# Software-pipelining the value products of both attention branches by one step on the tensor engine, with the matching order of PSUM reads on the scalar engine

A Trainium2 kernel in raw Bass, reviewed for correctness before it was run.

## The reference

~~~python
import math
import jax, jax.numpy as jnp
from jax import lax
import numpy as np
D_MODEL = 1024
BATCH = 1
SEQ = 512
DEPTH = 1
CHUNK = 64
Q_BLOCK = 128
EPS = 1e-6
NEG_INF = -1e30
MLA_HEADS = 8
MLA_Q_RANK = 384
MLA_KV_RANK = 256
MLA_NOPE_DIM = 64
MLA_ROPE_DIM = 32
MLA_V_DIM = 64
ROPE_BASE = 10000.0
SWA_Q_HEADS = 16
SWA_KV_HEADS = 2
SWA_GROUP = SWA_Q_HEADS // SWA_KV_HEADS
SWA_HEAD_DIM = 64
SWA_WINDOW = 128
SWA_WINDOW_CHUNKS = SWA_WINDOW // CHUNK
REL_BUCKETS = 32
REL_MAX_DIST = 128
D_FF = 2816
N_BRANCHES = 2
IN_SIZES = (MLA_Q_RANK, MLA_KV_RANK, MLA_ROPE_DIM,
            SWA_Q_HEADS * SWA_HEAD_DIM, SWA_KV_HEADS * SWA_HEAD_DIM, SWA_KV_HEADS * SWA_HEAD_DIM)
D_IN = sum(IN_SIZES)
IN_SPLIT_POINTS = tuple(int(s) for s in np.cumsum(IN_SIZES)[:-1])
MLA_OUT = MLA_HEADS * MLA_V_DIM
SWA_OUT = SWA_Q_HEADS * SWA_HEAD_DIM
kernel_name = "chunk_causal_hybrid_mla_swa_block"
def rms_norm(x, g):
    xf = x.astype(jnp.float32)
    y = xf * lax.rsqrt(jnp.mean(xf * xf, axis=-1, keepdims=True) + EPS)
    return (y * g.astype(jnp.float32)).astype(x.dtype)
def swiglu(x, w1, w3, w2):
    return (jax.nn.silu(x @ w1) * (x @ w3)) @ w2
def rope_tables(seq_len):
    inv_freq = ROPE_BASE ** (-jnp.arange(0, MLA_ROPE_DIM, 2, dtype=jnp.float32) / MLA_ROPE_DIM)
    ang = jnp.arange(seq_len, dtype=jnp.float32)[:, None] * inv_freq[None, :]
    return jnp.cos(ang), jnp.sin(ang)
def apply_rope(x, cos, sin):
    xf = x.astype(jnp.float32)
    x1, x2 = jnp.split(xf, 2, axis=-1)
    out = jnp.concatenate([x1 * cos - x2 * sin, x2 * cos + x1 * sin], axis=-1)
    return out.astype(x.dtype)
def t5_bucket(n):
    half = REL_BUCKETS // 2
    max_exact = half // 2
    ret = jnp.where(n < 0, half, 0)
    n = jnp.abs(n)
    large = max_exact + (jnp.log(jnp.maximum(n, 1).astype(jnp.float32) / max_exact)
                         / math.log(REL_MAX_DIST / max_exact) * (half - max_exact)).astype(jnp.int32)
    large = jnp.minimum(large, half - 1)
    return ret + jnp.where(n < max_exact, n, large)
def band_rel_bias(rel_table):
    qi = jnp.arange(CHUNK, dtype=jnp.int32)[:, None]
    kk = jnp.arange(SWA_WINDOW_CHUNKS * CHUNK, dtype=jnp.int32)[None, :]
    dist = qi + (SWA_WINDOW_CHUNKS - 1) * CHUNK - kk
    bias = rel_table[t5_bucket(dist)]
    return jnp.transpose(bias, (2, 0, 1)).astype(jnp.float32)
def mla_attention(c_q, c_kv, k_pe, cos, sin, q_norm, w_uq, kv_norm, w_ukv):
    B, S, _ = c_q.shape
    q = (rms_norm(c_q, q_norm) @ w_uq).reshape(B, S, MLA_HEADS, MLA_NOPE_DIM + MLA_ROPE_DIM)
    q_nope, q_pe = q[..., :MLA_NOPE_DIM], q[..., MLA_NOPE_DIM:]
    kv = (rms_norm(c_kv, kv_norm) @ w_ukv).reshape(B, S, MLA_HEADS, MLA_NOPE_DIM + MLA_V_DIM)
    k_nope, v = kv[..., :MLA_NOPE_DIM], kv[..., MLA_NOPE_DIM:]
    q_pe = apply_rope(q_pe, cos[:, None, :], sin[:, None, :])
    k_pe = apply_rope(k_pe, cos, sin)
    scale = (MLA_NOPE_DIM + MLA_ROPE_DIM) ** -0.5
    outs = []
    for i in range(S // Q_BLOCK):
        q0, q1 = i * Q_BLOCK, (i + 1) * Q_BLOCK
        logits = (jnp.einsum('bqhd,bkhd->bhqk', q_nope[:, q0:q1], k_nope[:, :q1])
                  + jnp.einsum('bqhr,bkr->bhqk', q_pe[:, q0:q1], k_pe[:, :q1]))
        logits = logits.astype(jnp.float32) * scale
        q_chunk = jnp.arange(q0, q1) // CHUNK
        k_chunk = jnp.arange(q1) // CHUNK
        mask = k_chunk[None, :] <= q_chunk[:, None]
        logits = jnp.where(mask[None, None], logits, NEG_INF)
        p = jax.nn.softmax(logits, axis=-1).astype(v.dtype)
        outs.append(jnp.einsum('bhqk,bkhd->bqhd', p, v[:, :q1]))
    return jnp.concatenate(outs, axis=1).reshape(B, S, MLA_OUT)
def swa_attention(q, k, v, rel_bias, sinks):
    B, S, _ = q.shape
    n_chunks = S // CHUNK
    W = SWA_WINDOW_CHUNKS
    q = q.reshape(B, n_chunks, CHUNK, SWA_KV_HEADS, SWA_GROUP, SWA_HEAD_DIM)
    def band(t):
        t = t.reshape(B, n_chunks, CHUNK, SWA_KV_HEADS, SWA_HEAD_DIM)
        tp = jnp.pad(t, ((0, 0), (W - 1, 0), (0, 0), (0, 0), (0, 0)))
        return jnp.concatenate([tp[:, j:j + n_chunks] for j in range(W)], axis=2)
    kb, vb = band(k), band(v)
    logits = jnp.einsum('bcqhgd,bckhd->bchgqk', q, kb).astype(jnp.float32) * (SWA_HEAD_DIM ** -0.5)
    logits = logits + rel_bias.reshape(SWA_KV_HEADS, SWA_GROUP, CHUNK, W * CHUNK)
    key_chunk = (jnp.arange(n_chunks)[:, None]
                 + (jnp.arange(W * CHUNK) // CHUNK)[None, :] - (W - 1))
    valid = key_chunk >= 0
    logits = jnp.where(valid[None, :, None, None, None, :], logits, NEG_INF)
    sink = sinks.astype(jnp.float32).reshape(SWA_KV_HEADS, SWA_GROUP)[None, None, :, :, None, None]
    m = jnp.maximum(jnp.max(logits, axis=-1, keepdims=True), sink)
    p = jnp.exp(logits - m)
    denom = jnp.sum(p, axis=-1, keepdims=True) + jnp.exp(sink - m)
    p = (p / denom).astype(vb.dtype)
    o = jnp.einsum('bchgqk,bckhd->bcqhgd', p, vb)
    return o.reshape(B, S, SWA_OUT)
def setup_inputs(seed: int = 0) -> dict:
    key = jax.random.key(seed)
    ks = jax.random.split(key, 24)
    def dense(k, fan_in, fan_out):
        return jax.random.normal(k, (DEPTH, fan_in, fan_out), jnp.float32) * fan_in ** -0.5
    def gain(k, dim):
        return 1.0 + 0.01 * jax.random.normal(k, (DEPTH, dim), jnp.float32)
    return {
        "x": jax.random.normal(ks[0], (BATCH, SEQ, D_MODEL), jnp.float32),
        "ffn1_norm": gain(ks[1], D_MODEL),
        "ffn1_w1": dense(ks[2], D_MODEL, D_FF),
        "ffn1_w3": dense(ks[3], D_MODEL, D_FF),
        "ffn1_w2": dense(ks[4], D_FF, D_MODEL),
        "mix_norm": gain(ks[5], D_MODEL),
        "w_in": dense(ks[6], D_MODEL, D_IN),
        "mla_q_norm": gain(ks[7], MLA_Q_RANK),
        "mla_w_uq": dense(ks[8], MLA_Q_RANK, MLA_HEADS * (MLA_NOPE_DIM + MLA_ROPE_DIM)),
        "mla_kv_norm": gain(ks[9], MLA_KV_RANK),
        "mla_w_ukv": dense(ks[10], MLA_KV_RANK, MLA_HEADS * (MLA_NOPE_DIM + MLA_V_DIM)),
        "rel_table": 0.5 * jax.random.normal(ks[11], (REL_BUCKETS, SWA_Q_HEADS), jnp.float32),
        "swa_sinks": 0.5 * jax.random.normal(ks[12], (DEPTH, SWA_Q_HEADS), jnp.float32),
        "w_gate": dense(ks[13], D_MODEL, N_BRANCHES * D_MODEL),
        "w_o_mla": dense(ks[14], MLA_OUT, D_MODEL),
        "w_o_swa": dense(ks[15], SWA_OUT, D_MODEL),
        "w_out": dense(ks[16], D_MODEL, D_MODEL),
        "ffn2_norm": gain(ks[17], D_MODEL),
        "ffn2_w1": dense(ks[18], D_MODEL, D_FF),
        "ffn2_w3": dense(ks[19], D_MODEL, D_FF),
        "ffn2_w2": dense(ks[20], D_FF, D_MODEL),
        "final_norm": 1.0 + 0.01 * jax.random.normal(ks[21], (D_MODEL,), jnp.float32),
    }
def reference(x, ffn1_norm, ffn1_w1, ffn1_w3, ffn1_w2, mix_norm, w_in, mla_q_norm, mla_w_uq,
              mla_kv_norm, mla_w_ukv, rel_table, swa_sinks, w_gate, w_o_mla, w_o_swa, w_out,
              ffn2_norm, ffn2_w1, ffn2_w3, ffn2_w2, final_norm):
    S = x.shape[1]
    rel_bias = band_rel_bias(rel_table)
    cos, sin = rope_tables(S)
    for l in range(DEPTH):
        x = x + 0.5 * swiglu(rms_norm(x, ffn1_norm[l]), ffn1_w1[l], ffn1_w3[l], ffn1_w2[l])
        h = rms_norm(x, mix_norm[l])
        proj = h @ w_in[l]
        c_q, c_kv, k_pe, q_s, k_s, v_s = jnp.split(proj, IN_SPLIT_POINTS, axis=-1)
        y_mla = mla_attention(c_q, c_kv, k_pe, cos, sin, mla_q_norm[l], mla_w_uq[l],
                              mla_kv_norm[l], mla_w_ukv[l]) @ w_o_mla[l]
        y_swa = swa_attention(q_s, k_s, v_s, rel_bias, swa_sinks[l]) @ w_o_swa[l]
        g_mla, g_swa = jnp.split(jax.nn.sigmoid(h @ w_gate[l]), N_BRANCHES, axis=-1)
        x = x + (g_mla * y_mla + g_swa * y_swa) @ w_out[l]
        x = x + 0.5 * swiglu(rms_norm(x, ffn2_norm[l]), ffn2_w1[l], ffn2_w3[l], ffn2_w2[l])
    return rms_norm(x, final_norm)
_drawn_inputs = setup_inputs
def setup_inputs(seed=0):
    import zlib
    import numpy as np
    out = dict(_drawn_inputs(seed))
    spreads = {}
    factors = {'ffn1_norm': 8.0,
     'mix_norm': 8.0,
     'mla_q_norm': 22.916,
     'mla_kv_norm': 25.453,
     'swa_sinks': 8.0,
     'ffn2_norm': 47.033,
     'final_norm': 30.078,
     'rel_table': 3.924}
    for name, (base, spread) in spreads.items():
        noise = np.random.default_rng([zlib.crc32(name.encode()), seed]).standard_normal(out[name].shape)
        drawn = base * np.exp(spread * noise) if base else spread * noise
        out[name] = __import__('jax').numpy.asarray(drawn.astype(out[name].dtype))
    for name, factor in factors.items():
        out[name] = (out[name] * factor).astype(out[name].dtype)
    return out
~~~

## The kernel before

This version passed the check below.

Parts that the change does not touch are left out, as marked.

~~~python
import concourse.bass as bass
from concourse import mybir
from contextlib import ExitStack
import numpy as np
D, S, FF = 1024, 512, 2816
P = 128
KD = D // P
EPS = 1e-6
CHUNK = 64
NC = S // CHUNK
TT = S // P
NEG = -1e30
QR, KVR, ROPE, NOPE, VD = 384, 256, 32, 64, 64
MH = 8
SH, SKV, SD = 16, 2, 64
SG = SH // SKV
BUCKETS, MAX_DIST = 32, 128
BAND = 2 * CHUNK
NDIST = BAND + CHUNK - 1
PARTS = (8, 8, 6)
UNIT = 8 * P
STAGED, SPLIT = 4, 2
U_KS, U_VS, U_QS, U_LAT, U_KPE, U_UK, U_UV, U_UQ, U_GATE, U_OA, U_OB, U_OUT, U_MIX = (
    0, 1, 2, 10, 15, 16, 17, 18, 21, 37, 41, 49, 57)
G_QS, G_LAT, G_SUM, G_SPREAD, G_KPE, G_UK, G_UV, G_UQ, G_GATE, G_OA, G_OB, G_OUT, G_MIX = (
    2, (10, 11, 12, 14, 16), {"kv": 13, "q": 18}, {"kv": 15, "q": 23}, 17, 19, 24, 28, 36, 52, 60, 68, 76)
FFN_UNITS = 2 * sum(PARTS) + KD * len(PARTS)
MIX_U = MIX_G = FFN_UNITS
FFN2_U, FFN2_G = MIX_U + U_MIX, MIX_G + G_MIX
UNITS = FFN2_U + FFN_UNITS
W_STEPS, M_STEPS = NC * 2, MH * TT
STEPS = W_STEPS + M_STEPS
def fillers():
# ... lines 34 to 45 left out
    plan = [pieces[:2]]
    for todo, steps in ((pieces[2:], W_STEPS - 3), (later, STEPS - W_STEPS + 3)):
        total, spent, at = sum(cost[p[0]] for p in todo), 0, 0
        for n in range(steps):
            plan.append([])
            while at < len(todo) and (spent + cost[todo[at][0]] / 2) * steps < total * (n + 1):
                spent += cost[todo[at][0]]
                plan[-1].append(todo[at])
# ... lines 54 to 77 left out
def trunk_layer(nc, x_t, gains, ffn1_w1, ffn1_w3, ffn1_w2, ffn2_w1, ffn2_w3, ffn2_w2, w_in, w_kpe, w_uk,
# ... lines 79 to 81 left out
    ALU, ACT, AX = mybir.AluOpType, mybir.ActivationFunctionType, mybir.AxisListType
    bias_rows = nc.dram_tensor("bias_rows", [SH, CHUNK, NDIST], f32)
    with ExitStack() as ctx:
        def sb(name, shape, dt=f32, scope=ctx):
            return scope.enter_context(nc.sbuf_tensor(name, shape, dt))
        def sem(name):
            return ctx.enter_context(nc.semaphore(name))
# ... lines 89 to 137 left out
        bank = [ctx.enter_context(nc.psum_tensor(f"bank{b}", [P, S], f32)) for b in range(8)]
        O_BANK, S_BANK, T_BANK, RMS_BANK, SUM_BANK = 2, 4, 6, 6, 7
# ... lines 140 to 160 left out
        swa_probs, mla_probs = sem("swa_probs"), sem("mla_probs")
        t_ready, t_read, pv_done, o_read = sem("t_ready"), sem("t_read"), sem("pv_done"), sem("o_read")
        swa_hi_done, swa_ready = sem("swa_hi_done"), sem("swa_ready")
        om_hi_done, om_ready = sem("om_hi_done"), sem("om_ready")
# ... lines 165 to 168 left out
        NORM_TILES = (KD, KD, KVR // P, QR // P, KD, KD)
# ... lines 170 to 175 left out
        LATENT = {"kv": (NORM_KV, (0, 1)), "q": (NORM_Q, (2, 3, 4))}
        PLAN = fillers()
        POOL_OUT = (6, 7)
        M_SCALE = float(NOPE + ROPE) ** -0.5
        FFNS = ((0, 0, 0, ffn1_w1, ffn1_w3, ffn1_w2), (FFN2_U, FFN2_G, sum(PARTS), ffn2_w1, ffn2_w3, ffn2_w2))
# ... lines 181 to 197 left out
        def m_step(n):
            m = n - W_STEPS
            return m // (2 * TT) * 2 + m % 2, m // 2 % TT
        PAIR_END = {W_STEPS + 2 * TT * (pair + 1) - 1: pair for pair in range(MH // 2)}
        block = ctx.enter_context(nc.Block())
        @block.sync
        def _(sp):
# ... lines 205 to 208 left out
            def ffn_loads(ub, w1, w3, w2):
                f0 = 0
                for nf in PARTS:
                    def up(i):
                        for j in range(2):
                            load(w1[f0 + 2 * i + j], ub + 2 * j, i)
                            if isinstance(i, int) and ub + i == 0 and j == 0:
                                sp.dma_start(x[:, 0, :], x_t[:, 0, :]).then_inc(x_in[0], 16)
                                sp.dma_start(x[:, 1, :], x_t[:, 1, :]).then_inc(x_in[1], 16)
                            load(w3[f0 + 2 * i + j], ub + 2 * j + 1, i)
                            if isinstance(i, int) and ub + i == 0 and j == 0:
                                for k in range(2, KD):
                                    sp.dma_start(x[:, k, :], x_t[:, k, :]).then_inc(x_in[k], 16)
# ... lines 222 to 267 left out
        def _(pool):
# ... lines 269 to 286 left out
            def ffn_program(fb, n, of, bring=None):
                root(of)
                for p, nf in enumerate(PARTS):
# ... lines 290 to 296 left out
                    fb += nf
                    if p == 0 and bring:
                        bring()
                clear_acc(n)
# ... lines 301 to 329 left out
            def filler(kind, t, part):
                rope_rows = slice(NOPE, NOPE + ROPE)
                if kind == "latent" and part == 1:
                    n, first = (NORM_KV, 0) if t < 2 else (NORM_Q, 2)
                    alone(acc_done, sq_base[n] + t - first + 1)
                    add_square(n, t - first)
                elif kind == "sum":
                    alone(root_ready, LATENT[part][0] + 1)
                    root(LATENT[part][0])
                elif kind == "kpe" and part == 1:
                    alone(kpe_ready, 1)
                    pool.wait_ge(kpe_step, 2)
# ... lines 342 to 349 left out
            for piece in PLAN[0]:
                filler(*piece)
            for n in range(STEPS):
                if n + 1 < W_STEPS:
                    normalise(n + 1)
                for piece in PLAN[n + 1]:
# ... lines 356 to 372 left out
        def _(act):
# ... lines 374 to 378 left out
            def split_hi(u, i=0):
                if isinstance(i, int) and u + 4 * i >= UNITS:
                    return
                act.wait_ge(staged_in[u % STAGED], 16 * (u // STAGED + 1) + 16 * i)
# ... lines 383 to 456 left out
            def exponentials(n):
                b = bank[S_BANK + n % 2]
                act.wait_ge(max_ready, n + 1)
                if n >= 2:
                    act.wait_ge(t_ready, n - 1)
                if n < W_STEPS:
                    nc.scalar.activation(sinkd[:, n % 2, :], sinkd[:, n % 2, :], ACT.Exp)
                    for t in range(4):
# ... lines 465 to 467 left out
                else:
                    keys = query_keys(m_step(n)[1])
                    nc.scalar.activation(probs[:, n % 2, 0:keys], b[:, 0:keys], ACT.Exp, bias=nmax[:, n % 2, 0:1],
                                         scale=M_SCALE, accum_out=den[:, n % 2, 0:1]).then_inc(exp_done, 1)
            def read_transposed(n):
                cols = S if n < W_STEPS else query_keys(m_step(n)[1])
                act.wait_ge(t_ready, n + 1)
                if n >= 2:
                    act.wait_ge(pv_done, n - 1)
                nc.scalar.activation(probs_t[:, n % 2, 0:cols], bank[T_BANK + n % 2][:, 0:cols], ACT.Copy)\
                    .then_inc(t_read, 1)
            def read_output(n):
                if n < W_STEPS:
                    c, half = n // 2, n % 2
                    act.wait_ge(pv_done, n + 1)
                    nc.scalar.activation(qs[:, 2 * half:2 * half + 2, c, :, :],
                                         bank[O_BANK][:, half * 2 * P:(half + 1) * 2 * P]
                                         .rearrange("p (a b c) -> p a b c", a=2, b=2),
                                         ACT.Copy).then_inc(o_read, 1)
                elif n in PAIR_END:
                    pair = PAIR_END[n]
                    act.wait_ge(pv_done, n + 1)
                    nc.scalar.activation(qm[:, 2 * pair, :], bank[O_BANK][:, :], ACT.Copy)\
                        .then_inc(o_read, 1)
            def om_hi(pairs):
                for pair in pairs:
                    act.wait_ge(s_ready, STEPS)
                    act.wait_ge(o_read, W_STEPS + pair + 1)
                    nc.scalar.activation(om[:, 0, pair, :], qm[:, 2 * pair, :], ACT.Copy).then_inc(om_hi_done, 1)
            def filler(kind, t, part):
                if kind == "latent" and part == 1:
                    split_hi(u + U_LAT + t + SPLIT)
                    n, first = (NORM_KV, 0) if t < 2 else (NORM_Q, 2)
                    act.wait_ge(grp_read, g + G_LAT[t] + 1)
                    square_free(n, t - first)
                    square(n, lat[:, t, :], t - first)
                elif kind == "round":
                    act.wait_ge(grp_read, g + G_SPREAD[part] + 1)
                    for k in LATENT[part][1]:
                        nc.scalar.activation(lat_hi[:, k, :], lat[:, k, :], ACT.Copy).then_inc(lat_hi_done, 1)
                elif kind == "kpe" and part == 1:
                    split_hi(u + U_KPE + SPLIT)
                elif kind == "uk":
                    act.wait_ge(grp_read, g + G_UK + t)
                    act.wait_ge(grp_ready, g + G_UK + t + 1)
                    b = filler_bank(G_UK + t)
                    nc.scalar.activation(km[0:NOPE, 2 * t, :], b[0:NOPE, :], ACT.Copy)
                    nc.scalar.activation(km[0:NOPE, 2 * t + 1, :], b[NOPE:2 * NOPE, :], ACT.Copy).then_inc(grp_read, 1)
                    if t == 3:
                        split_hi(u + U_UK + SPLIT)
                elif kind == "uv":
                    act.wait_ge(grp_read, g + G_UV + t)
                    act.wait_ge(grp_ready, g + G_UV + t + 1)
                    nc.scalar.activation(vm[:, t, :], filler_bank(G_UV + t)[:, :], ACT.Copy).then_inc(grp_read, 1)
                    if t == 3:
                        split_hi(u + U_UV + SPLIT)
                elif kind == "uq":
                    act.wait_ge(grp_ready, g + G_UQ + t + 1)
                    nc.scalar.activation(qm[0:NOPE, t, :], filler_bank(G_UQ + t)[0:NOPE, :], ACT.Copy)\
                        .then_inc(q_nope, 1)
                    for w in range(U_UQ, U_GATE):
                        if groups_by(u + w) == g + G_UQ + t + 1:
                            split_hi(u + w + SPLIT)
                elif kind == "gate" and part == 1:
                    split_hi(u + U_GATE + t + SPLIT)
                    act.wait_ge(grp_read, g + G_GATE + t + 1)
                    nc.scalar.activation(gates[:, t // 2, t % 2, :], gates[:, t // 2, t % 2, :], ACT.Tanh,
                                         scale=0.5).then_inc(gate_tanh, 1)
            for w in range(U_LAT):
                if w == U_LAT - 1:
                    exponentials(0)
                split_hi(u + w + SPLIT)
                if w == 4:
                    act.wait_ge(vband_banked, 1)
                    for half in range(2):
                        nc.scalar.activation(vband[:, 4 * half:4 * half + 4, :].rearrange("p a b -> p (a b)"),
                                             bank[S_BANK + half][:, :], ACT.Copy).then_inc(vband_ready, 1)
            exponentials(1)
            for piece in PLAN[0]:
                filler(*piece)
            for n in range(STEPS):
                if n >= 1:
                    read_output(n - 1)
                read_transposed(n)
                if n + 2 < STEPS:
                    exponentials(n + 2)
                for piece in PLAN[n + 1]:
                    filler(*piece)
            om_hi(range(3))
            read_output(STEPS - 1)
            om_hi((3,))
            filler("gate", 2 * KD - 1, 1)
            def swa_hi(k):
                act.wait_ge(grp_ready, g + G_OA)
                nc.scalar.activation(xg_hi[:, k, :].rearrange("p (c q) -> p c q", c=NC), qs[:, k // 2, :, k % 2, :],
                                     ACT.Copy).then_inc(swa_hi_done, 1)
            for d in range(KD):
                swa_hi(d)
                if d % 2 == 1:
                    split_hi(u + U_OA + d // 2 + SPLIT)
            def ob_tiles(i):
                for j in range(4):
                    split_hi(u + U_OB + j + SPLIT, i)
                    act.wait_ge(sum_made, j + 1 + 4 * i)
                    nc.scalar.activation(summed[:, 4 * i + j, 0, :], gsum[:, j % 2, :], ACT.Copy)\
                        .then_inc(sum_hi_done, 1)
            loop(act, 2, ob_tiles)
            loop(act, 2, lambda i: down_tiles(u + U_OUT, g + G_OUT, NORM_X2, 2, i))
            ffn_program(FFN2_U, FFN2_G, sum(PARTS), NORM_OUT, None)
            act.wait_ge(rms_banked, spread_at[NORM_OUT])
            nc.scalar.activation(rms[:, :], bank[RMS_BANK][:, :], ACT.Copy).then_inc(rms_ready, 1)
        @block.vector
        def _(dve):
            def split_lo(u, i=0):
                if isinstance(i, int) and u + 4 * i >= UNITS:
                    return
                dve.wait_ge(hi_done, u + 1 + 4 * i)
                nc.vector.tensor_tensor(w_lo[:, u % SPLIT, :], staged[:, u % STAGED, :],
                                        w_hi[:, u % SPLIT, :].bitcast(f32), ALU.subtract).then_inc(lo_done, 1)
            def scale_lo(layer, t, i=0):
                k = 4 * i + t
                dve.wait_ge(xg_hi_done, KD * layer + t + 1 + 4 * i)
                nc.vector.scalar_tensor_tensor(out=xg_lo[:, k, :], in0=x[:, k, :],
                                               scalar=gain[:, layer * KD + k, :],
                                               in1=xg_hi[:, k, :].bitcast(f32), op0=ALU.mult, op1=ALU.subtract)\
                    .then_inc(xg_ready, 1)
            def variance(n, b, signal):
                dve.wait_ge(*summed_at[n])
                nc.vector.tensor_scalar(var[:, :], b[:, 0:TT], 1.0 / norm_width[n], EPS, ALU.mult, ALU.add)\
                    .then_inc(signal, 1)
            def rstd_columns(n):
                step = 3 * n
                def done(ins):
                    nonlocal step
                    ins.then_inc(rstd_step, 1)
                    step += 1
                    dve.wait_ge(rstd_step, step)
                dve.wait_ge(root_ready, n + 1)
                if n == 0:
                    dve.wait_ge(table_in, 1)
                done(nc.vector.tensor_tensor(corr[:, :], rstd[:, :], rstd[:, :], ALU.mult))
                done(nc.vector.scalar_tensor_tensor(out=corr[:, :], in0=corr[:, :], scalar=-0.5, in1=var[:, :],
                                                    op0=ALU.mult, op1=ALU.mult))
                done(nc.vector.scalar_tensor_tensor(out=rstd[:, :], in0=corr[:, :], scalar=1.5, in1=rstd[:, :],
                                                    op0=ALU.add, op1=ALU.mult))
                nc.vector.tensor_tensor(diag[:, :, :], idn[:, :].unsqueeze(1).to_broadcast([P, TT, P]),
                                        rstd[:, :].unsqueeze(2).to_broadcast([P, TT, P]), ALU.mult)\
                    .then_inc(diag_ready, 1)
            def read_rms(n):
                dve.wait_ge(rms_banked, spread_at[n])
                nc.vector.tensor_copy(rms[:, :], bank[RMS_BANK][:, :]).then_inc(rms_ready, 1)
                dve.wait_ge(rms_ready, spread_at[n])
            def read_a(g, j, i):
                dve.wait_ge(grp_ready, g + 1 + 4 * i)
                nc.vector.tensor_tensor(a_rms[:, j, :], bank[g % 4][:, :], rms[:, :], ALU.mult).then_inc(grp_read, 1)
            def finish_silu(f, j, i):
                dve.wait_ge(tanh_done, f + 1 + 2 * i)
                nc.vector.scalar_tensor_tensor(out=silu[:, j, :], in0=silu[:, j, :], scalar=1.0, in1=a_rms[:, j, :],
                                               op0=ALU.add, op1=ALU.mult).then_inc(silu_step, 1)
# ... lines 627 to 689 left out
            def scores(n):
# ... lines 691 to 696 left out
                if n >= 2:
                    dve.wait_ge(exp_done, n - 1)
                if n < W_STEPS:
                    c, half = n // 2, n % 2
                    tiles = b[:, :].rearrange("p (t k) -> p t k", t=4)
# ... lines 702 to 718 left out
            def normalise(n):
# ... lines 720 to 723 left out
                dve.wait_ge(exp_done, n + 1)
                if n < W_STEPS:
                    if n >= 2:
                        dve.wait_ge(swa_probs, n - 1)
                    done(nc.vector.tensor_tensor(den[:, n % 2, :], den[:, n % 2, :], sinkd[:, n % 2, :], ALU.add))
                    nc.vector.reciprocal(rden[:, n % 2, :], den[:, n % 2, :]).then_inc(swa_rden, 1)
                else:
                    keys = query_keys(m_step(n)[1])
                    if n < W_STEPS + 2:
                        dve.wait_ge(swa_probs, n - 1)
                    done(nc.vector.reciprocal(rden[:, n % 2, 0:1], den[:, n % 2, 0:1]))
# ... lines 735 to 741 left out
            def filler(kind, t, part):
                if kind == "latent" and part == 1:
                    gg = g + G_LAT[t]
                    dve.wait_ge(grp_ready, gg + 1)
# ... lines 746 to 764 left out
                elif kind == "rest":
                    for k in LATENT[part][1]:
                        dve.wait_ge(lat_hi_done, k + 1)
                        nc.vector.tensor_tensor(lat_lo[:, k, :], lat[:, k, :], lat_hi[:, k, :].bitcast(f32),
                                                ALU.subtract).then_inc(lat_ready, 1)
                elif kind == "kpe" and part == 1:
                    gg = g + G_KPE
                    dve.wait_ge(grp_ready, gg + 1)
# ... lines 773 to 780 left out
                elif kind == "uk":
# ... lines 782 to 784 left out
                    for h in range(max(2 * t, 1), 2 * t + 2):
                        nc.vector.tensor_copy(km[NOPE:NOPE + ROPE, h, :], km[NOPE:NOPE + ROPE, 0, :])\
                            .then_inc(kpe_ready, 1)
                elif kind == "uv" and t == 3:
                    split_lo(u + U_UV + SPLIT)
                elif kind == "uq":
# ... lines 791 to 803 left out
                    for w in range(U_UQ, U_GATE):
                        if groups_by(u + w) == gg + 1:
                            split_lo(u + w + SPLIT)
                elif kind == "gate" and part == 1:
                    gg = g + G_GATE + t
                    dve.wait_ge(grp_ready, gg + 1)
# ... lines 810 to 845 left out
            for piece in PLAN[0]:
                filler(*piece)
            for n in range(STEPS):
                if n + 1 < STEPS:
                    normalise(n + 1)
                if n + 2 < STEPS:
                    scores(n + 2)
                for piece in PLAN[n + 1]:
# ... lines 854 to 895 left out
        def _(pe):
# ... lines 897 to 914 left out
            def pair_product(u, g, src, nk, i=0, arrive=None):
                for half in range(2):
                    for j in range(2):
# ... lines 918 to 920 left out
                        for k in range(half * nk // 2, (half + 1) * nk // 2):
                            if arrive and j == 0:
                                pe.wait_ge(arrive[0], arrive[1] + k + 1)
                            last = three(bank[(g + j) % 4][:, :], slice(k * P, (k + 1) * P), u + j, *src(k),
# ... lines 925 to 951 left out
                            bring()
                        sum_squares(n)
                        product(u + 2, g + 2, from_x, KD)
                        spread_rms(n)
                        product(u + 3, g + 3, from_x, KD)
                        with pe.Fori(1, nf // 2) as i:
                            up(i)
                    else:
                        loop(pe, nf // 2, up)
                    u, g = u + 2 * nf, g + 2 * nf
                    def down(i):
                        for j in range(4):
                            product(u + j, g + j, from_hidden, nf, i, arrive=(h_ready, fb) if j == 0 else None)
                    loop(pe, KD // 4, down)
                    u, g, fb = u + KD, g + KD, fb + nf
            def relative_bias():
                pe.wait_ge(rel_in, 32)
                nc.tensor.matmul(bank[S_BANK][0:SH, 0:NDIST], rel[:, :], hot[:, :], start=True, stop=True)\
                    .then_inc(rel_banked, 1)
                pe.wait_ge(const_in, 16 * 5)
            ffn_program(0, 0, 0, 0, NORM_X1, relative_bias)
            u, g = MIX_U, MIX_G
            def scores(n):
                b = bank[S_BANK + n % 2]
                if n < 2:
                    pe.wait_ge(vband_ready, 2)
                    pe.wait_ge(grp_read, g + G_QS + 4 * (n + 1))
                else:
                    pe.wait_ge(exp_done, n - 1)
                if n < W_STEPS:
                    c, half = n // 2, n % 2
                    for j in range(2):
                        pair = 2 * half + j
                        last = nc.tensor.matmul(b[:, j * 2 * BAND:(j + 1) * 2 * BAND],
                                                qs[:, pair, c, :, :].rearrange("p a b -> p (a b)"),
                                                ks[:, :, c * CHUNK:c * CHUNK + BAND], start=True, stop=True)
                    last.then_inc(s_ready, 1)
                else:
                    h, i = m_step(n)
                    if i == 0:
                        pe.wait_ge(q_ready, h + 1)
                        pe.wait_ge(kpe_ready, MH)
                    rows = slice(0, NOPE + ROPE)
                    nc.tensor.matmul(b[:, 0:query_keys(i)], qm[rows, h, norm_rows(i)], km[rows, h, 0:query_keys(i)],
                                     start=True, stop=True).then_inc(s_ready, 1)
            pair_product(u, g, from_x, KD, arrive=(xg_ready, KD))
            sum_squares(NORM_MIX)
            for w in range(U_QS, U_LAT):
                product(u + w, g + w, from_x, KD)
                if w == U_QS:
                    spread_rms(NORM_MIX)
                if w == 3:
                    pe.wait_ge(grp_read, g + U_VS + 1)
                    pe.wait_ge(rel_copied, 1)
                    for c in range(NC):
                        last = nc.tensor.transpose(bank[S_BANK + c // 4][:, (c % 4) * P:(c % 4 + 1) * P],
                                                   vs_t[:, c * CHUNK:c * CHUNK + BAND], idn[:, :])
                    last.then_inc(vband_banked, 1)
                if w == U_LAT - 2:
                    scores(0)
            def transposes(n):
                b = bank[T_BANK + n % 2]
                if n < W_STEPS:
                    pe.wait_ge(swa_probs, n + 1)
                else:
                    pe.wait_ge(mla_probs, n - W_STEPS + 1)
                if n >= 2:
                    pe.wait_ge(t_read, n - 1)
                for t in range(4 if n < W_STEPS else m_step(n)[1] + 1):
                    to = (t % 2) * 2 + t // 2 if n < W_STEPS else t
                    last = nc.tensor.transpose(b[:, to * P:(to + 1) * P], probs[:, n % 2, t * P:(t + 1) * P], idn[:, :])
                last.then_inc(t_ready, 1)
            def swa_values(n):
                half = n % 2
                pe.wait_ge(t_read, n + 1)
                if n >= 2:
                    pe.wait_ge(o_read, n - 1)
                for h in range(SKV):
                    rows = slice(h * SD, (h + 1) * SD)
                    last = nc.tensor.matmul(bank[O_BANK][rows, half * 2 * P:(half + 1) * 2 * P], vband[:, n // 2, rows],
                                            probs_t[:, n % 2, h * 2 * P:(h + 1) * 2 * P], start=True, stop=True)
                last.then_inc(pv_done, 1)
            def mla_values(n):
                h, i = m_step(n)
                pe.wait_ge(t_read, n + 2)
                if i == 0:
                    pe.wait_ge(o_read, W_STEPS + h // 2)
                    pe.wait_ge(grp_read, g + G_UV + TT)
                for t in range(i + 1):
                    for head in (h, h + 1):
                        rows = slice((head - h) * VD, (head - h + 1) * VD)
                        e = nc.tensor.matmul(bank[O_BANK][rows, norm_rows(i)],
                                             vm[:, t, head * VD:(head + 1) * VD],
                                             probs_t[:, (n + head - h) % 2, norm_rows(t)],
                                             start=t == 0, stop=t == i)
                        if t == i:
                            e.then_inc(pv_done, 1)
            def latent(t):
                return lat_hi[:, t, :], lat_lo[:, t, :]
            def next_bank(r):
                pe.wait_ge(grp_read, g + r - 2)
                return filler_bank(r)
            def half_product(uu, r, half, width=P):
                if half == 0:
                    unit_ready(uu)
                    next_bank(r)
                for k in range(4 * half, 4 * half + 4):
                    last = three(filler_bank(r)[0:width, :], slice(k * width, (k + 1) * width), uu, *from_x(k),
                                 k == 0, k == KD - 1)
                if half == 1:
                    last.then_inc(grp_ready, 1)
            def filler(kind, t, part):
                if kind == "latent":
                    half_product(u + U_LAT + t, G_LAT[t], part)
                elif kind == "kpe":
                    half_product(u + U_KPE, G_KPE, part, 2 * ROPE)
                elif kind == "gate":
                    half_product(u + U_GATE + t, G_GATE + t, part)
                elif kind == "sum":
                    sum_squares(LATENT[part][0], next_bank(G_SUM[part]), grp_ready)
                elif kind == "spread":
                    spread_rms(LATENT[part][0], next_bank(G_SPREAD[part]), grp_ready)
                elif kind == "uk":
                    unit_ready(u + U_UK)
                    o = next_bank(G_UK + t)[:, :]
                    pe.wait_ge(lat_ready, 2)
                    for k in range(2):
                        last = three(o, slice((2 * t + k) * P, (2 * t + k + 1) * P), u + U_UK, *latent(k),
                                     k == 0, k == 1)
                    last.then_inc(grp_ready, 1)
                elif kind == "uv":
                    unit_ready(u + U_UV)
                    slot = (u + U_UV) % SPLIT
                    o = next_bank(G_UV + t)[:, :]
                    for k in range(2):
                        vh, vl = (w[:, slot, k * S:(k + 1) * S] for w in (w_hi, w_lo))
                        ch, cl = (v[:, k, norm_rows(t)] for v in (lat_hi, lat_lo))
                        nc.tensor.matmul(o, ch, vh, start=k == 0, stop=False)
                        nc.tensor.matmul(o, ch, vl, start=False, stop=False)
                        last = nc.tensor.matmul(o, cl, vh, start=False, stop=k == 1)
                    last.then_inc(grp_ready, 1)
                elif kind == "uq":
                    o = next_bank(G_UQ + t)[:, :]
                    pe.wait_ge(lat_ready, 5)
                    for k in range(3):
                        tile = 3 * t + k
                        unit_ready(u + U_UQ + tile // 8)
                        last = three(o, slice((tile % 8) * P, (tile % 8 + 1) * P), u + U_UQ + tile // 8,
                                     *latent(2 + k), k == 0, k == 2)
                    last.then_inc(grp_ready, 1)
            filler(*PLAN[0][0])
            scores(1)
            for piece in PLAN[0][1:]:
                filler(*piece)
            for n in range(STEPS):
                if n + 2 < STEPS:
                    scores(n + 2)
                transposes(n)
                for piece in PLAN[n + 1]:
                    filler(*piece)
                if n < W_STEPS:
                    swa_values(n)
                elif n % 2 == 1:
                    mla_values(n - 1)
            filler("gate", 2 * KD - 1, 0)
            filler("gate", 2 * KD - 1, 1)
            pe.wait_ge(om_ready, MH // 2)
            for d in range(KD):
                uu, gg = u + U_OA + d // 2, g + G_OA + d
                unit_ready(uu)
                if d < 2:
                    pe.wait_ge(grp_read, gg - 1)
                o = bank_free(gg)[:, :]
                for k in range(4):
                    tile = d % 2 * 4 + k
                    last = three(o, slice(tile * P, (tile + 1) * P), uu, om[:, 0, k, :], om[:, 1, k, :], k == 0, k == 3)
                last.then_inc(grp_ready, 1)
            pe.wait_ge(swa_ready, KD)
            def ob_tiles(i):
                for j in range(4):
                    product(u + U_OB + j, g + G_OB + j, from_x, KD, i)
            def from_sum(k):
                return summed[:, k, 0, :], summed[:, k, 1, :]
            def out_tiles(i):
                pair_product(u + U_OUT, g + G_OUT, from_sum, KD, i, arrive=(sum_ready, 0))
                for j in (2, 3):
                    product(u + U_OUT + j, g + G_OUT + j, from_sum, KD, i)
            loop(pe, 2, ob_tiles)
            loop(pe, 2, out_tiles)
            ffn_program(FFN2_U, FFN2_G, sum(PARTS), 2, NORM_X2)
            sum_squares(NORM_OUT)
            pe.wait_ge(sq_done, sq_base[NORM_OUT + 1])
            for t in range(TT):
                last = nc.tensor.matmul(bank[RMS_BANK][:, t:t + 1], sq[:, (sq_base[NORM_OUT + 1] - 1) % 2, norm_rows(t)],
                                        one[:, 0:1], start=True, stop=True)
            last.then_inc(ss_ready, 1)
            spread_rms(NORM_OUT)
def buckets():
    half = BUCKETS // 2
    exact = half // 2
    n = BAND - 1 - np.arange(NDIST)
    a = np.abs(n)
    large = exact + (np.log(np.maximum(a, 1).astype(np.float32) / np.float32(exact))
                     / np.float32(np.log(MAX_DIST / exact)) * np.float32(half - exact)).astype(np.int32)
    return np.where(n < 0, half, 0) + np.where(a < exact, a, np.minimum(large, half - 1))
def constants():
    onehot = (np.arange(BUCKETS)[:, None] == buckets()[None, :]).astype(np.float32)
    inv = np.float32(10000.0) ** (-np.arange(0, ROPE, 2, dtype=np.float32) / np.float32(ROPE))
    ang = inv[:, None] * np.arange(S, dtype=np.float32)[None, :]
    cos, sin = np.cos(ang), np.sin(ang)
    rope = np.concatenate([cos, cos, -sin, sin] * 2).astype(np.float32)
    mask = np.zeros((P, P), np.float32)
    mask[:CHUNK, CHUNK:] = NEG
    return dict(ident=np.eye(P, dtype=np.float32), ones=np.ones((P, P), np.float32), onehot=onehot, rope=rope, mask=mask)
def lay_out(a):
    def tiles(w):
        k, m = w.shape
        return w.reshape(k // P, P, m // P, P).transpose(2, 1, 0, 3).reshape(m // P, P, k)
    def columns(v):
        return v.reshape(-1, P).T
    w_in, w_uq, w_ukv = a["w_in"][0], a["mla_w_uq"][0], a["mla_w_ukv"][0]
    kv0 = QR + KVR
    swap = np.concatenate([np.arange(ROPE // 2, ROPE), np.arange(ROPE // 2)])
    q0 = kv0 + ROPE
    k0 = q0 + SH * SD
    heads = np.arange(SH).reshape(SKV, SG).T.reshape(-1)
    q_cols = w_in[:, q0:k0].reshape(D, SH, SD)[:, heads].reshape(D, SH * SD)
    big = np.concatenate([w_in[:, QR:kv0], w_in[:, 0:QR], w_in[:, k0:], q_cols], axis=1)
    kpe = w_in[:, kv0:q0]
    kpe = np.concatenate([kpe, kpe[:, swap]], axis=1)
    uq = w_uq.reshape(QR, MH, NOPE + ROPE)
    uq = np.concatenate([uq, uq[:, :, NOPE + swap]], axis=2)
    uq = uq.reshape(3, P, MH, P).transpose(2, 0, 1, 3).reshape(3, 8, P, P).transpose(0, 2, 1, 3)
    ukv = w_ukv.reshape(KVR, MH, NOPE + VD)
    uk = tiles(ukv[:, :, :NOPE].reshape(KVR, MH * NOPE))
    uv = ukv[:, :, NOPE:].reshape(2, P, MH * VD).transpose(1, 0, 2)
    gate = tiles(a["w_gate"][0]).reshape(2, KD, P, D).transpose(1, 0, 2, 3)
    oa = tiles(a["w_o_mla"][0]).reshape(4, 2, P, 4 * P).transpose(0, 2, 1, 3)
    ob = a["w_o_swa"][0].reshape(SH, SD, D)[heads].reshape(SH * SD, D)
    gains = np.concatenate([columns(a[k].reshape(-1)) for k in
                            ("ffn1_norm", "mix_norm", "ffn2_norm", "final_norm", "mla_kv_norm", "mla_q_norm")], axis=1)
# ... lines 1193 to 1204 left out
def kernel(**inputs):
# ... lines 1206 to 1209 left out
    for name, a in lay_out({k: np.asarray(v) for k, v in inputs.items()}).items():
        a = np.ascontiguousarray(a)
        arrays[f"in_{name}"] = a
        args[name] = nc.dram_tensor(f"in_{name}", a.shape, mybir.dt.from_np(a.dtype), kind="ExternalInput").ap()
    args["out"] = nc.dram_tensor("out", (P, KD, S), mybir.dt.float32, kind="ExternalOutput").ap()
# ... lines 1215 to 1219 left out
~~~

## The change

The value products of each attention step are issued one step later, after the next step's scores and transposes, so that the tensor engine does not stall on the scalar engine's copy of the transposed probabilities. The scalar engine copies the transposed probabilities of step n before it evacuates the output of step n-1. The window products wait for the previous output to be read explicitly, and the last latent-attention product is issued between the two halves of the last gate tile.

~~~diff
--- before.py
+++ after.py
@@ -545,11 +545,11 @@
             exponentials(1)
             for piece in PLAN[0]:
                 filler(*piece)
             for n in range(STEPS):
+                read_transposed(n)
                 if n >= 1:
                     read_output(n - 1)
-                read_transposed(n)
                 if n + 2 < STEPS:
                     exponentials(n + 2)
                 for piece in PLAN[n + 1]:
                     filler(*piece)
@@ -1023,10 +1023,10 @@
                 last.then_inc(t_ready, 1)
             def swa_values(n):
                 half = n % 2
                 pe.wait_ge(t_read, n + 1)
-                if n >= 2:
-                    pe.wait_ge(o_read, n - 1)
+                if n >= 1:
+                    pe.wait_ge(o_read, n)
                 for h in range(SKV):
                     rows = slice(h * SD, (h + 1) * SD)
                     last = nc.tensor.matmul(bank[O_BANK][rows, half * 2 * P:(half + 1) * 2 * P], vband[:, n // 2, rows],
                                             probs_t[:, n % 2, h * 2 * P:(h + 1) * 2 * P], start=True, stop=True)
@@ -1106,15 +1106,16 @@
             for n in range(STEPS):
                 if n + 2 < STEPS:
                     scores(n + 2)
                 transposes(n)
+                if 1 <= n <= W_STEPS:
+                    swa_values(n - 1)
+                elif n > W_STEPS and n % 2 == 0:
+                    mla_values(n - 2)
                 for piece in PLAN[n + 1]:
                     filler(*piece)
-                if n < W_STEPS:
-                    swa_values(n)
-                elif n % 2 == 1:
-                    mla_values(n - 1)
             filler("gate", 2 * KD - 1, 0)
+            mla_values(STEPS - 2)
             filler("gate", 2 * KD - 1, 1)
             pe.wait_ge(om_ready, MH // 2)
             for d in range(KD):
                 uu, gg = u + U_OA + d // 2, g + G_OA + d
~~~

## The check

The check is the build for the chip, then a run in the instruction-level simulator with its race detector on. The run must end, and the outputs must be finite and agree with the reference within bounds. The ways it can end:

A. it passes
B. a data race: two accesses to the same memory (SBUF, PSUM or DRAM) that nothing orders, a PSUM bank conflict among them
C. a semaphore race: a wait that different increments can meet, or an increment or clear that is not ordered with a wait and can change what the wait sees
D. deadlock or hang: instructions wait on each other for ever, whether the build finds the cycle, the simulator stops, or the run times out
E. NaN or inf turns up in an output or on the way
F. wrong values: finite, but they differ from the reference by more than the check allows
G. a read of memory that was never written or still holds another tile's data, or an access out of bounds
H. the build refuses the kernel: no space, an operand or instruction that the hardware rules do not allow, or a check of the builder such as low-precision accumulation
I. the chip stops the program with an error

## The review, before the run

Constants: `W_STEPS` = 16 and `STEPS` = 48. Below, SC, T and V are the PE's scores, transposes and values; RT, RO and EXP are ACT's `read_transposed`, `read_output` and `exponentials`; F is a filler list.

**Coverage.** `1 <= n <= W_STEPS` issues `swa_values(0..15)`. Even n from 18 to 46 issues `mla_values(16..44)`, and `mla_values(STEPS - 2)` adds 46. Each product runs exactly once, so `pv_done` still ends at 16 + 32 = 48.

**O_BANK (bank 2), PE writes against ACT reads.** This place deserves the least trust. The two window halves share one bank. The Trainium skill's PSUM page says a collision depends on bank and quadrant, not on address, so disjoint columns do not help.
- Formerly `t_read >= n+1` implied RO(n-1), because ACT did RO first. The swap removes that implication.
- The new `pe.wait_ge(o_read, n)` restores it: V(n) needs RO(0..n-1). RO(n) needs `pv_done >= n+1`, so writes and reads alternate strictly.
- V(0) needs no earlier output. The q groups that used bank 2 were read before SC(1), through `grp_read >= g + G_QS + 8`.
- For latent attention, at `i == 0` the wait `o_read >= W_STEPS + h // 2` covers RO(15) for pair 0 and RO(23), RO(31), RO(39) for pairs 1 to 3. No RO falls inside a pair.

**probs_t, two slots.** RT(n) writes slot n%2 after `pv_done >= n-1`. This wait used to be mostly implied by RO and now carries the load.
- In the window phase, V(n-2) raises the count to exactly n-1.
- At the join, RT(16) needs 15, RT(17) needs 16 and RT(18) needs 17. The value 17 is the first increment of `mla_values(16)`, from head h, which reads slot 0, the slot RT(18) overwrites. RT(19) needs 18, the increment of head h+1, which reads slot 1.
- The same holds for every later pair.

**T_BANK and probs.** T(n) waits for `t_read >= n-1`, and EXP(n) waits for `t_ready >= n-1`. Both name the right slot and neither relied on V's position.

**Deadlock.** In trip n the PE does SC(n+2), T(n), V(n-1), F(n+1). ACT does RT(n), RO(n-1), EXP(n+2), F(n+1).
- RT(n) needs T(n), which precedes V(n-1) on the PE.
- V(n-1) needs RT(n-1) and RO(n-2), both in ACT trip n-1.
- RO(n-1) needs V(n-1) in PE trip n, which has no need of ACT trip n.
- SC(n+2) needs EXP(n), from ACT trip n-2.
- For even latent steps, RT(n+2) needs `mla_values(n)` in PE trip n+2. That needs RT(n+1) and, at a pair start, an RO from two trips earlier.
- At a pair end, RO(23) in ACT trip 24 needs `pv_done` 24, from `mla_values(22)` in PE trip 24.

No cycle appears.

**Order against fillers.** V(n) formerly stood after F(n+1) and before F(n+2), and it still does. The `G_UV + TT` wait therefore asks nothing new of the plan. Only SC and T moved ahead of V, so storage reuse that depends on filler order is unaffected.

**Tail.** Gate 15's first half now precedes `mla_values(46)`. It needs weight splits and group reads made inside the loop, not RO(47). ACT's RO(47) waits for `pv_done` 48 and does not block that half. The gate's open accumulation is in a filler bank; such halves already straddled value products. The second half still raises `grp_ready` after the values, so `swa_hi`'s wait on `G_OA` covers them. Output tile d = 2 reuses bank 2 only after `om_ready >= 4`, which follows RO(47).

**qs and qm overwritten by RO.** SC of the same step or head is earlier in PE order than the V whose `pv_done` RO awaits.

**Semaphores.** In the code shown, `o_read` and `t_read` are raised by ACT only and `pv_done` by PE only. Counts are monotone and in order.

**Numerics and layout.** Operands, start flags and slices are unchanged.

The remaining doubt is a hidden DVE or Pool line that used `t_ready` or `t_read` as proof of finished values or outputs.

A 92%, B 3%, C 1%, D 2%, E 0.5%, F 1%, G 0.3%, H 0.2%, I 0%.

Forecast: A

## The result

The version passed the check.

## An earlier try

An earlier version of this change failed with a data race:

~~~text
PsumBankConflict: PSUM bank conflict (core 0): Activation READ(bank2) and the earlier PE WRITE(bank2) both use PSUM bank 2, partitions 0-31, and nothing orders them: the earlier instruction is PE instruction #1928 and engine Activation is only synchronized with PE instructions through #1909. Two engines may not access one 2048-byte PSUM bank within the same 32-partition quadrant at the same time, reads included and whether or not their bytes overlap (here partitions 0-63 on PE and 0-127 on Activation): the bank is one single-ported RAM per partition and the hardware does not arbitrate. On trn2 the NEFF runs to completion and NRT reports TRAINIUM_NC_ERROR_TYPE_PSUM_COLLISION (NRT_EXEC_COMPLETED_WITH_ERR, code 1004), a colliding read can return corrupted data and a colliding Activation or DVE write is mostly dropped; measured for every pairing of a PE write, an Activation read or write and a DVE read or write in one block, clean across quadrants and across banks. Order the two with a semaphore wait, or put them on different banks. (neuron-cc's scheduler fences such pairs, in a pass concourse does not run; Tile serializes the accesses to each PSUM bank.)
[cut]
~~~

From that version to this one:

~~~diff
--- before.py
+++ after.py
@@ -540,21 +540,21 @@
                 if w == 4:
                     act.wait_ge(vband_banked, 1)
                     for half in range(2):
                         nc.scalar.activation(vband[:, 4 * half:4 * half + 4, :].rearrange("p a b -> p (a b)"),
                                              bank[S_BANK + half][:, :], ACT.Copy).then_inc(vband_ready, 1)
             exponentials(1)
             for piece in PLAN[0]:
                 filler(*piece)
             for n in range(STEPS):
-                if n >= 2:
-                    read_output(n - 2)
                 read_transposed(n)
+                if n >= 1:
+                    read_output(n - 1)
                 if n + 2 < STEPS:
                     exponentials(n + 2)
                 for piece in PLAN[n + 1]:
                     filler(*piece)
             om_hi(range(3))
             read_output(STEPS - 1)
             om_hi((3,))
             filler("gate", 2 * KD - 1, 1)
             def swa_hi(k):
@@ -1018,20 +1018,20 @@
                 if n >= 2:
                     pe.wait_ge(t_read, n - 1)
                 for t in range(4 if n < W_STEPS else m_step(n)[1] + 1):
                     to = (t % 2) * 2 + t // 2 if n < W_STEPS else t
                     last = nc.tensor.transpose(b[:, to * P:(to + 1) * P], probs[:, n % 2, t * P:(t + 1) * P], idn[:, :])
                 last.then_inc(t_ready, 1)
             def swa_values(n):
                 half = n % 2
                 pe.wait_ge(t_read, n + 1)
-                if n >= 2:
-                    pe.wait_ge(o_read, n - 1)
+                if n >= 1:
+                    pe.wait_ge(o_read, n)
                 for h in range(SKV):
                     rows = slice(h * SD, (h + 1) * SD)
                     last = nc.tensor.matmul(bank[O_BANK][rows, half * 2 * P:(half + 1) * 2 * P], vband[:, n // 2, rows],
                                             probs_t[:, n % 2, h * 2 * P:(h + 1) * 2 * P], start=True, stop=True)
                 last.then_inc(pv_done, 1)
             def mla_values(n):
                 h, i = m_step(n)
                 pe.wait_ge(t_read, n + 2)
                 if i == 0:
~~~

## Which parts matter

Each of these was run through the same check:

- the change without its part at lines 549 to 551 (from `if n >= 1:`) of the kernel before: passed the check
- the change without its part at lines 1027 to 1028 (from `if n >= 2:`) of the kernel before: failed with a data race ("PsumBankConflict: PSUM bank conflict (core 0): PE WRITE(bank2) and the earlier Activation READ(bank2) both use PSUM bank 2, partitions 0-31, and nothing orders them: the earlier instruction is Activation instruction #182 and engine PE is only synchronized with Activation instructions through #181. Two engines may not access one 2048-byte PSUM bank within the same 32-partition quadrant at the same time, reads included and whether or not their bytes overlap (here partitions 0-127 on Activation and 0-63 on PE): the bank is one single-ported RAM per partitio")
- the change without its part at lines 1110 to 1117 (from `for piece in PLAN[n + 1]:`) of the kernel before: passed the check

## Why

The change rests on one pair of accesses to bank 2, `O_BANK`. The PE writes it in `swa_values` and `mla_values`, and ACT reads it in `read_output`. Below, V(n) is `swa_values(n)`, RT(n) is `read_transposed(n)` and RO(n) is `read_output(n)`.

**V(n) against RO(n-1).** Consecutive window steps write different column halves of bank 2 on the same partitions. The Trainium skill's page "PSUM — Partial Sum Buffer" counts collisions by bank and 32-partition quadrant, so different columns do not separate them.

Before the change ACT ran RO(n-1) and then RT(n). The wait `pe.wait_ge(t_read, n + 1)` therefore also proved RO(n-1) done. With RT(n) first, `t_read` at n+1 proves only RO(n-2). The new `pe.wait_ge(o_read, n)` names RO(n-1) directly, since RO(0) to RO(n-1) raise `o_read` to n. In the other direction RO(n) waits `act.wait_ge(pv_done, n + 1)`. Writes and reads of the bank alternate.

**The runs decide this.**
- With the old wait restored and the rest of the change kept, the run failed: a PE write of bank 2 against Activation instruction #182, with the PE synchronized only through #181. That is what the order RT(n), RO(n-1) gives when only RT(n) is waited for.
- The earlier try ran RO(n-2) before RT(n) and kept `pe.wait_ge(o_read, n - 1)`. There RO(n-1) came in the trip after that of RT(n), so V(n) could write first. The detector named the same missing order from the other side, as an Activation read after a PE write.
- With the old ACT order and the rest of the change, the run passed. RO(n-1) then precedes RT(n), so `t_read` covers it again. That run kept the new wait, so the rest is read from the code: the swap is what makes the new wait necessary; moving the products later does not.
- With the old PE loop and the rest of the change, the run also passed. The explicit wait does not depend on where the products stand.

A wait of `n + 1` would be a slip the other way: V(n) would wait for RO(n), which waits for V(n). This was not run.

**Latent steps.** The first product of a pair waits `pe.wait_ge(o_read, W_STEPS + h // 2)`. For h = 0 that is 16, after RO(15); for h = 2 it is 17, after RO(23). No output is read inside a pair. The wait did not change.

**`probs_t`.** RT(n) writes slot n%2 after `act.wait_ge(pv_done, n - 1)`. In the window steps V(n-2) brings the count to exactly n-1. Across the join, RT(18) needs 17, the first increment of `mla_values(16)`, from the head that read slot 0.

**No cycle.** In PE trip n the transposes of step n come before V(n-1). In ACT trip n, RT(n) comes before RO(n-1). RT(n) waits for the transposes, and RO(n-1) for V(n-1). V(n-1) waits for RT(n-1) and RO(n-2), both in ACT trip n-1, so each of these waits points to an earlier place.

**The tail.** `mla_values(STEPS - 2)` stands after the loop, between the halves of the last gate tile, so `pv_done` still reaches 48.

The runs do not show whether the new order saves time, nor do they test the latent waits or the tail placement one by one. Some DVE, Pool and filler lines are left out. For those, only the pass speaks.

## On a chip

The pass shows order, not speed: that the PE stalls less on ACT's copy rests on nothing shown. Each `pv_done` increment sits on a matmul itself; by the Trainium skill's "TensorE: Matmul & The Clock Gate" matmuls complete in program order, so the last one's increment should cover the earlier one on a chip too, but no chip run is shown.

## The review in hindsight

The forecast was right. The deciding step was "The swap removes that implication", followed by the count showing that `pe.wait_ge(o_read, n)` restores it. The run without the new wait failed on exactly that pair, in bank 2. Naming bank and quadrant instead of columns was also needed, because the two window halves never share bytes.

One statement is too broad, without effect on the verdict. Of RT(n)'s wait on `pv_done` the review says it "used to be mostly implied by RO and now carries the load". In the window phase RO(n-2), in ACT trip n-1, already waits `act.wait_ge(pv_done, n + 1)` with its own n, which is a count of n-1. That stands before RT(n) on the same engine, so the wait is still implied up to RT(17). From RT(18) on, RT's own wait does the work at even n, where `mla_values(n - 2)` now stands after the transposes of step n. At the pair ends RO(23) covers RT(25) in both orders, but it covered RT(24) only in the old one, so RT(24), RT(32) and RT(40) too now rest on their own wait.

## What to carry to other kernels

When two instructions on one engine swap places, list each semaphore raised by the one that moves ahead and ask what else its waiters relied on; here `t_read` had silently covered the read of the output bank. Replace the lost implication with a wait on the semaphore of the event that is really needed, and count it to the exact step. In PSUM make that check per bank and quadrant: disjoint columns of one bank still need ordering between engines.
